# A change to a kernel

A Trainium2 kernel in raw Bass. Each change is traced through the code before it is run; then its result is given, and at the end why.

## The inputs

From the reference program:

~~~python
D_MODEL = 1024
BATCH = 1
SEQ = 128
DEPTH = 2
DEC_BATCH = 1
DEC_SEQ = 256
PAST_LEN = 128
GRID_W = 64
BLOCK_Q = 128
N_HEADS = 8
N_KV_HEADS = 2
HEAD_DIM = 64
Q_PER_KV = N_HEADS // N_KV_HEADS
ATTN_W = N_HEADS * HEAD_DIM
KV_W = N_KV_HEADS * HEAD_DIM
N_FREQ = HEAD_DIM // 4
ROPE_THETA = 10000.0
CHUNK = 128
SGU_GROUPS = 4
SGU_W = 512
SGU_GW = SGU_W // SGU_GROUPS
R_HEADS = 8
R_HEAD = 64
RW = R_HEADS * R_HEAD
LORA_W = 64
LORA_A = 64
LORA_G = 128
CONV_W = 3
DECAY_SCALE = 0.606531
GN_EPS = 64e-5
N_BRANCH = 3
N_EXPERTS = 64
TOP_K = 6
D_EXPERT = 128
D_SHARED = 256
ROUTED_SCALE = 2.5
EPS = 1e-6
IN_SIZES = (ATTN_W, KV_W, KV_W, SGU_W, SGU_W, 3 * RW, 2 * LORA_W, 2 * LORA_A, LORA_G, N_BRANCH * D_MODEL)
N_IN = ATTN_W + 2 * KV_W + 2 * SGU_W + 3 * RW + 2 * LORA_W + 2 * LORA_A + LORA_G + N_BRANCH * D_MODEL
kernel_name = 'hybrid_dit_prefix_ctx_step'
~~~

The reference program's inputs, by name, type and shape:

~~~text
x_prompt: float32 [1, 128, 1024]
x_sample: float32 [1, 256, 1024]
cache_k: float32 [1, 2, 128, 2, 64]
cache_v: float32 [1, 2, 128, 2, 64]
state_wkv: float32 [1, 2, 2, 8, 64, 64]
c: float32 [1, 1024]
c_ctx: float32 [1024]
mod_w: float32 [2, 1024, 6144]
mod_b: float32 [2, 6144]
norm1_g: float32 [2, 1024]
norm2_g: float32 [2, 1024]
w_in: float32 [2, 1024, 6784]
q_norm: float32 [2, 64]
k_norm: float32 [2, 64]
sgu_norm_g: float32 [2, 512]
sgu_ws: float32 [2, 4, 128, 128]
sgu_bs: float32 [2, 4, 128]
rwkv_conv: float32 [2, 3, 1536]
rwkv_w0: float32 [2, 2, 512]
rwkv_w2: float32 [2, 2, 64, 512]
rwkv_a0: float32 [2, 2, 512]
rwkv_a2: float32 [2, 2, 64, 512]
rwkv_g2: float32 [2, 128, 512]
rwkv_k_k: float32 [2, 512]
rwkv_k_a: float32 [2, 512]
rwkv_r_k: float32 [2, 8, 64]
rwkv_ln_g: float32 [2, 512]
rwkv_ln_b: float32 [2, 512]
proj_attn: float32 [2, 512, 1024]
proj_sgu: float32 [2, 512, 1024]
proj_rwkv: float32 [2, 512, 1024]
w_out: float32 [2, 1024, 1024]
router_w: float32 [2, 1024, 64]
router_bias: float32 [2, 64]
exp_gate: float32 [2, 64, 1024, 128]
exp_up: float32 [2, 64, 1024, 128]
exp_down: float32 [2, 64, 128, 1024]
sh_gate: float32 [2, 1024, 256]
sh_up: float32 [2, 1024, 256]
sh_down: float32 [2, 256, 1024]
~~~

## The kernel

This version passes the check below. Parts that the changes do not touch are left out, as marked.

~~~python
from contextlib import ExitStack
import numpy as np
import concourse.bass as bass
from concourse import mybir
F32 = mybir.dt.float32
F32R = mybir.dt.float32r
U32 = mybir.dt.uint32
ALU = mybir.AluOpType
ACT = mybir.ActivationFunctionType
AX = mybir.AxisListType.X
P = 128
D = 1024
KD = D // P
# ... lines 14 to 18 left out
HD = 64
QT = 4
DECAY = 0.606531
# ... lines 22 to 25 left out
SLOTS = 2
SLOT_W = KD * 3 * P
C_MOD = 0
MOD_A, MOD_B = 6, 10
C_IN = C_MOD + MOD_A
C_MODB = C_IN + 10
C_MERGE = C_MODB + MOD_B
# ... lines 33 to 39 left out
    at, out = 0, {}
# ... lines 41 to 44 left out
MAT, N_MAT = offsets([("sgu_ws", 512), ("w2", 512), ("a2", 512), ("g2", 512), ("router", KD * N_EXP),
                      ("ctx_kT", P), ("ctx_v", P), ("state0", 512)])
VEC, N_VEC = offsets([("g1", KD), ("g2n", KD), ("mod_b", 48), ("qn", 1), ("kn", 1), ("sgu_g", 4),
                      ("conv", 36), ("w0", 8), ("a0", 8), ("k_k", 4), ("k_a", 4), ("r_k", 4),
# ... lines 49 to 53 left out
CVW = 386
CV_AT = [0, 129, 257]
LEVELS = 7
# ... lines 57 to 59 left out
SCANS = [(0, 0), (1, 0), (0, 1), (1, 2), (0, 2), (1, 1)]
def program(nc, xT, weights, params, rows, consts, yT, new_k, new_v, new_s, depth=DEPTH):
    combine_dram = nc.dram_tensor("combine", (N_EXP + SHARED, T), F32).ap()
    with ExitStack() as ctx:
# ... lines 64 to 82 left out
        small = sb("small", [P, 64])
        epscol = sb("epscol", [P, 4])
        ps = ctx.enter_context(nc.psum_tensor("ps", [P, 8, 512], F32))
# ... lines 86 to 89 left out
        def v_(name, i=0, n=1):
            return vec[:, VEC[name] + i:VEC[name] + i + n]
        def m_(name, n=512):
            return mat[:, MAT[name]:MAT[name] + n]
# ... lines 94 to 96 left out
        def at(off, *shape):
            n = int(np.prod(shape))
            assert off + n <= ARENA, (off, shape)
            a = arena[:, off:off + n]
            if len(shape) == 2:
                a = a.rearrange("p (a b) -> p a b", a=shape[0])
            if len(shape) == 3:
                a = a.rearrange("p (a b c) -> p a b c", a=shape[0], b=shape[1])
            return a
# ... lines 106 to 110 left out
        XW, XA, XG = (at(i * T, T) for i in range(3))
# ... lines 112 to 128 left out
        RS1 = at(A0 + 8 * T, T)
        H1 = at(A0 + 9 * T, KD, T)
        CV = at(ARENA - 12 * CVW, 12, CVW)
        B1 = A0
        KK = at(B1, QT, CVW); B1 += QT * CVW
        VTM = at(B1, NT, 512); B1 += NT * 512
        KS = at(B1, QT, CVW); B1 += QT * CVW
# ... lines 136 to 156 stand in the diff
        E_SQ = at(E0, QT, T)
        E_RS = at(E0 + 4 * T, QT, T)
        E_B = at(E0 + 8 * T, QT, T)
        MG_hi = rounded("MG_hi", 0, KD, T)
        MG_lo = rounded("MG_lo", 8 * T, KD, T)
        GT = at(16 * T, 2, 3, T)
# ... lines 163 to 191 left out
        def lsem(name):
            s = sem(name)
            layer_sems.append(s)
            return s
        slot_filled = [lsem(f"slot{s}_filled") for s in range(SLOTS)]
        slot_taken = [lsem(f"slot{s}_taken") for s in range(SLOTS)]
        hi_ready, parts_used = lsem("hi_ready"), lsem("parts_used")
        e_hi, e_lo, e_down, e_prod, e_hid_hi = (lsem(n) for n in ("e_hi", "e_lo", "e_down", "e_prod", "e_hid_hi"))
        mod_row_filled, mod_row_ready, modb_filled, modb_ready = (
            lsem(n) for n in ("mod_row_filled", "mod_row_ready", "modb_filled", "modb_ready"))
# ... lines 202 to 206 left out
        raw_zeroed = lsem("raw_zeroed")
        qsq_ready, qsq_summed, qroot_ready, qk_normed = (lsem(n) for n in ("qsq_ready", "qsq_summed", "qroot_ready", "qk_normed"))
        rot_filled, qk_ready = lsem("rot_filled"), lsem("qk_ready")
        kout_filled, kout_ready, kv_written = lsem("kout_filled"), lsem("kout_ready"), lsem("kv_written")
        s_filled, s_max, p_exp, p_ready = (lsem(n) for n in ("s_filled", "s_max", "p_exp", "p_ready"))
        pt_filled, pt_ready, pv_filled, oattn_ready = (lsem(n) for n in ("pt_filled", "pt_ready", "pv_filled", "oattn_ready"))
# ... lines 213 to 219 stand in the diff
        block_ready = lsem("block_ready")
        y_filled, y_ready, xy_filled, inv_ready = (lsem(n) for n in ("y_filled", "y_ready", "xy_filled", "inv_ready"))
        sh_ready, r_filled, r_ready, u_filled, u_ready = (lsem(n) for n in ("sh_ready", "r_filled", "r_ready", "u_filled", "u_ready"))
        os_filled, os_ready = lsem("os_filled"), lsem("os_ready")
        state_written = lsem("state_written")
        state_ready = lsem("state_ready")
# ... lines 226 to 264 left out
        def take_lo(eng, do, m):
            eng.wait_ge(hi_ready, m + 1)
            n = raw_of(m)
            do(eng.tensor_tensor(W_lo[m % 2][:, :], slot[n % SLOTS][:, :], W_hi[m % 2][:, :].bitcast(F32), ALU.subtract),
               slot_taken[n % SLOTS], n // SLOTS + 1)
        @block.sync
        def _(eng):
            eng.dma_start(con[:, :], consts).then_inc(const_landed, 16)
            eng.dma_start(X[:, :, :], xT.rearrange("(k p) t -> p k t", p=P)).then_inc(const_landed, 16)
            with eng.Fori(0, depth) as layer:
# ... lines 275 to 283 left out
                eng.dma_start(row[:, :], rows[bass.ds(layer, 1), :].to_broadcast([P, N_ROW])).then_inc(par_landed, 16)
                with eng.Fori(1, N_CHUNKS // SLOTS) as i:
                    for s in range(SLOTS):
                        eng.wait_ge(slot_taken[s], i)
# ... lines 288 to 296 left out
        def _(eng):
            do0 = InOrder(eng, pool_ready)
            for i, v in enumerate((EPS, 1e-12, GN_EPS, 0.0)):
# ... lines 300 to 305 left out
            with eng.Fori(0, depth) as layer:
# ... lines 307 to 310 left out
                for n, (d, c) in enumerate(SCANS):
                    for lv in range(LEVELS):
                        for g in range(2):
                            eng.wait_ge(gram_ready, 8 * n + 4 * g + 4)
                            if n or lv:
                                eng.wait_ge(y_filled, 2 * LEVELS * n + 2 * lv + g - 1)
                            if lv == 1:
                                eng.wait_ge(inv_ready, 2 * LEVELS * n + g + 1)
                            m = CON["level"] + (d * LEVELS + lv) * P
                            do(eng.tensor_tensor(BL[:, g, :].rearrange("p (u t) -> p u t", u=4),
                                                 G[:, 4 * g:4 * g + 4, 0:P],
                                                 con[:, None, m:m + P].to_broadcast([P, 4, P]), ALU.mult), block_ready)
                eng.wait_ge(ct_written, 16)
                def weight_rows(i):
                    for s in range(SLOTS):
                        eng.dma_start(CBC[:, s, :], combine_dram[bass.ds(i * SLOTS + s, 1), :]
                                      .to_broadcast([P, T])).then_inc(row_landed[s], 16)
# ... lines 328 to 334 left out
        def _(eng):
# ... lines 336 to 339 left out
            with eng.Fori(0, depth) as layer:
                do = InOrder(eng, act_step)
                def norm_input(squares, SQ, summed, root, RS):
                    do(eng.activation(SQ[:, :, :], X[:, :, :], ACT.Square), squares)
                    eng.wait_ge(summed, 1)
                    do(eng.activation(RS, ps[:, 1, 0:T], ACT.Sqrt, bias=epscol[:, 0:1], scale=1.0 / D), root)
                def mod_rows(c, bank):
                    eng.wait_ge(mod_row_filled, c + 1)
                    do(eng.activation(mod_row[:, c % 2, :], ps[0:2, bank, 0:3 * P], ACT.Copy), mod_row_ready)
                for c in range(MOD_A):
                    mod_rows(c, 2 + c % 2)
# ... lines 351 to 353 left out
                for c in range(10):
                    if c == 4:
                        for j in range(5):
                            eng.wait_ge(qsq_summed, j + 1)
                            do(eng.activation(RS5[:, j, :], ps[:, 4 + j % 4, 0:T], ACT.Sqrt, bias=epscol[:, 0:1],
                                              scale=1.0 / HD), qroot_ready)
                    for n, dst, func in zip(Z_ACT, (XG, XW, XA), (ACT.Sigmoid, ACT.Tanh, ACT.Copy)):
# ... lines 361 to 372 left out
                for u in range(24 + 2):
                    if u < 24:
# ... lines 375 to 378 left out
                        do(eng.activation(PM[:, u % 3, 0:n], ps[:, 4 + u % 3, 0:n], ACT.Exp,
                                          bias=att_small[:, 1, u:u + 1], scale=HD ** -0.5,
# ... lines 381 to 391 left out
                for t in range(NT):
                    do(eng.activation(SSQ, SV[:, t, :], ACT.Square, accum_out=small[:, t:t + 1]))
                do(eng.activation(small[:, 4:7], small[:, 0:3], ACT.Sqrt, bias=epscol[:, 0:1], scale=1.0 / 512), sv_root)
                eng.wait_ge(kksq_ready, 1)
                for j in range(QT):
                    eng.wait_ge(kk_summed, j + 1)
                    do(eng.activation(G[:, 4 + j, 0:CVW - 1], ps[:, 4 + j, 0:CVW - 1], ACT.Sqrt, bias=epscol[:, 1:2]), kk_root)
# ... lines 399 to 428 stand in the diff
                                          ps[:, b, 0:QT * HD].rearrange("p (j i) -> p j i", j=QT), ACT.Copy), r_ready)
                    eng.wait_ge(u_filled, n + 1)
                    do(eng.activation(USB, ps[:, 3, :], ACT.Copy, scale=-1.0), u_ready)
                eng.dma_start(new_s[bass.ds(layer, 1), :, :].rearrange("l p n -> (l p) n"),
                              SOUT.rearrange("p d n -> p (d n)")).then_inc(state_written, 16)
                for j in range(QT):
                    eng.wait_ge(gn_summed, QT + j + 1)
                    do(eng.activation(E_RS[:, j, :], ps[:, 4 + j, 0:T], ACT.Sqrt, bias=epscol[:, 2:3], scale=1.0 / HD), gn_root)
# ... lines 437 to 440 left out
                for n in range(KD):
                    for b in range(3):
# ... lines 443 to 445 left out
                        do(eng.activation(GT[:, n % 2, b, :], ps[:, b, 0:T], ACT.Sigmoid), g_ready)
# ... lines 447 to 452 left out
                do(eng.activation(SC, ps[:, 0, 0:NT * N_EXP].rearrange("p (t e) -> p t e", t=NT), ACT.Sigmoid), score_ready)
# ... lines 454 to 456 left out
                def hi_part(i, s, part, used, count):
# ... lines 458 to 462 left out
                    o = slice(part * D, (part + 1) * D)
# ... lines 464 to 487 left out
        def _(eng):
            eng.wait_ge(const_landed, 32)
            with eng.Fori(0, depth) as layer:
                do = InOrder(eng, dve_step)
                def sum2(out, a, b, op=ALU.add, s=None):
# ... lines 493 to 495 left out
                def add_mod_b(a, b, bank, col, s=None):
                    do(eng.tensor_tensor(mod[:, a:b, :], ps[:, bank, col:col + 2 * (b - a)].rearrange("p (m g) -> p m g", g=2),
                                         v_("mod_b", a, b - a)[:, :, None].to_broadcast([P, b - a, 2]), ALU.add), s)
                def amplitude(i, g, m):
                    do(eng.tensor_scalar(amp[:, i, :, :], mod[:, m * KD:(m + 1) * KD, :], 1.0, None, ALU.add))
                    do(eng.tensor_tensor(amp[:, i, :, :], amp[:, i, :, :],
                                         v_(g, 0, KD)[:, :, None].to_broadcast([P, KD, 2]), ALU.mult))
                add_mod_b(0, 3 * MOD_A, 0, 0)
                amplitude(0, "g1", 1)
                def modulated(i, shift, root, RS, H, ready):
                    eng.wait_ge(root, 1)
                    do(eng.reciprocal(RS, RS))
                    do(eng.tensor_tensor(H, X[:, :, :], RS[:, None, :].to_broadcast([P, KD, T]), ALU.mult))
                    for g, (a, b) in enumerate(GROUPS):
                        for k in range(KD):
                            do(eng.tensor_scalar(H[:, k, a:b], H[:, k, a:b], amp[:, i, k, g:g + 1],
                                                 mod[:, shift * KD + k, g:g + 1], ALU.mult, ALU.add))
                    do(eng.tensor_copy(H_hi[:, :, :], H), ready)
                    do(eng.tensor_tensor(H_lo[:, :, :], H, H_hi[:, :, :].bitcast(F32), ALU.subtract), ready)
# ... lines 515 to 517 left out
                def out_of(n, dst, src):
                    eng.wait_ge(z_filled, n + 1)
                    do(eng.tensor_copy(dst, src), z_dve)
                for c in range(10):
                    for n in Z_OF[c]:
                        bank = ps[:, n % 4, :]
                        if n < 5:
                            out_of(n, QK[:, n, :], bank[:, 0:T])
                        elif n == 5:
                            out_of(n, VT, bank[:, 0:T].rearrange("p (t n) -> p t n", t=NT))
                        elif n < 10:
                            out_of(n, SU[:, n - 6, :], bank[:, 0:T])
                        elif n < 13:
                            out_of(n, SV[:, n - 10, 0:256], bank[:, 0:256])
                        elif n < 16:
                            out_of(n, SV[:, n - 13, 256:512], bank[:, 0:256])
                        elif n not in Z_ACT:
# ... lines 535 to 537 left out
                            do(eng.tensor_copy(RAW[:, n - 17, 1:1 + CTX], bank[:, 0:CTX]))
                            do(eng.tensor_copy(RAW[:, n - 17, 2 + CTX:2 + T], bank[:, CTX:T]), z_dve)
# ... lines 540 to 544 left out
                do(eng.scalar_tensor_tensor(QK[:, 0:4, :], QK[:, 0:4, :], v_("qn"), RS5[:, 0:4, :], ALU.mult, ALU.mult))
                do(eng.scalar_tensor_tensor(QK[:, 4, :], QK[:, 4, :], v_("kn"), RS5[:, 4, :], ALU.mult, ALU.mult), qk_normed)
# ... lines 547 to 551 left out
                do(eng.tensor_tensor(QK[:, :, CTX:T], SQ5[:, :, CTX:T], ROT5, ALU.add), qk_ready)
                for u in range(24 + 9):
                    if u < 24:
# ... lines 555 to 557 left out
                        do(eng.tensor_scalar(att_small[:, 1, u:u + 1], att_small[:, 0, u:u + 1], -HD ** -0.5, None,
# ... lines 559 to 571 left out
                do(eng.reciprocal(small[:, 8:11], small[:, 4:7]))
                for t in range(NT):
                    do(eng.tensor_scalar(SV[:, t, :], SV[:, t, :], small[:, 8 + t:9 + t], None, ALU.mult), sv_normed)
                for g in range(4):
                    eng.wait_ge(sgu_filled, g + 1)
                    do(eng.scalar_tensor_tensor(SGT, ps[:, g % 2, 0:T].rearrange("p (t i) -> p t i", t=NT),
                                                v_("sgu_g", g),
                                                row[:, None, ROW["sgu_b"] + g * P:ROW["sgu_b"] + (g + 1) * P]
                                                .to_broadcast([P, NT, P]), ALU.mult, ALU.add), sgu_drained)
                    do(eng.tensor_tensor(o_sgu[:, g, :], SGT.rearrange("p t i -> p (t i)"), SU[:, g, :], ALU.mult))
                for j in range(12):
                    w = [v_("conv", i * 12 + j) for i in range(3)]
                    o = CV[:, j, 0:CVW - 1]
                    do(eng.tensor_scalar(o, RAW[:, j, 0:385], w[0], None, ALU.mult))
                    do(eng.scalar_tensor_tensor(o, RAW[:, j, 1:386], w[1], o, ALU.mult, ALU.add))
                    do(eng.scalar_tensor_tensor(o, RAW[:, j, 2:387], w[2], o, ALU.mult, ALU.add), cv_ready)
                R_, K_, V_ = CV[:, 0:4, :], CV[:, 4:8, :], CV[:, 8:12, :]
                W1 = CVW - 1
                for j in range(QT):
                    do(eng.tensor_scalar(KK[:, j, 0:W1], K_[:, j, 0:W1], v_("k_k", j), None, ALU.mult))
                do(eng.tensor_tensor(G[:, 0:4, 0:W1], KK[:, :, 0:W1], KK[:, :, 0:W1], ALU.mult), kksq_ready)
# ... lines 593 to 605 stand in the diff
                        do(eng.tensor_tensor_scan(dst, one, src, 0.0, ALU.mult, ALU.add))
# ... lines 607 to 638 stand in the diff
                            k = 2 * LEVELS * n + 2 * lv + g + 1
                            if lv == 0:
                                eng.wait_ge(y_filled, k)
                                eye = ident[:, None, :].to_broadcast([P, 4, P])
                                do(eng.tensor_tensor(XG4[:, :, 0, :], eye, ps[:, g, :].rearrange("p (u t) -> p u t", u=4), ALU.subtract))
                                do(eng.tensor_tensor(XG4[:, :, 1, :], eye, BL[:, g, :].rearrange("p (u t) -> p u t", u=4),
                                                     ALU.subtract), inv_ready)
                            elif lv < LEVELS - 1:
                                eng.wait_ge(xy_filled, 2 * (LEVELS - 1) * n + 2 * (lv - 1) + g + 1)
                                do(eng.tensor_tensor(XG4, XG4, ps[:, 4 + 2 * g:6 + 2 * g, :].rearrange(
                                    "p a (u x t) -> p (a u) x t", u=2, x=2), ALU.subtract), inv_ready)
                            else:
# ... lines 651 to 656 stand in the diff
                    do(eng.tensor_copy(O_, src)) if first else do(eng.tensor_tensor(O_, O_, src, ALU.add))
                    to = (SOUT if c == 0 else SL)[:, d, :].rearrange("p (j i) -> p j i", j=QT)
                    src = ps[:, 5, 0:QT * HD].rearrange("p (j i) -> p j i", j=QT)
# ... lines 660 to 666 stand in the diff
                    do(eng.scalar_tensor_tensor(E_B[:, j, :], ps[:, j, 0:T], -1.0 / HD, E_B[:, j, :], ALU.mult, ALU.add))
                do(eng.tensor_tensor(E_SQ, E_B, E_B, ALU.mult), gn_ready)
                eng.wait_ge(gn_root, QT)
                do(eng.reciprocal(E_RS, E_RS))
                do(eng.tensor_tensor(E_B, E_B, E_RS, ALU.mult))
                for j in range(QT):
                    do(eng.tensor_scalar(E_B[:, j, :], E_B[:, j, :], v_("ln_g", j), v_("ln_b", j), ALU.mult, ALU.add), gn_done)
                for j in range(QT):
                    for (a, b), o in zip(GROUPS, (0, 129)):
                        do(eng.scalar_tensor_tensor(E_SQ[:, j, a:b], R_[:, j, o:o + b - a], v_("r_k", j),
                                                    KS[:, j, o:o + b - a], ALU.mult, ALU.mult), bonus_ready)
                for j in range(QT):
# ... lines 679 to 681 left out
                    do(eng.tensor_tensor(E_B[:, j, :], E_B[:, j, :], E_RS[:, j, :], ALU.add))
# ... lines 683 to 687 left out
                for n in range(KD):
# ... lines 689 to 692 left out
                    do(eng.tensor_tensor(MT[:, 0, :], MT[:, 0, :], MT[:, 1, :], ALU.add))
                    do(eng.tensor_tensor(MT[:, 0, :], MT[:, 0, :], MT[:, 2, :], ALU.add))
                    do(eng.tensor_copy(MG_hi[:, n, :], MT[:, 0, :]))
                    do(eng.tensor_tensor(MG_lo[:, n, :], MT[:, 0, :], MG_hi[:, n, :].bitcast(F32), ALU.subtract), mg_ready)
                    take_lo(eng, do, S_MERGE + n + 2)
                amplitude(1, "g2n", 4)
                def residual(n, gate, src, s):
                    for g, (a, b) in enumerate(GROUPS):
                        do(eng.scalar_tensor_tensor(X[:, n, a:b], src[:, a:b], mod[:, gate * KD + n, g:g + 1],
                                                    X[:, n, a:b], ALU.mult, ALU.add), s)
# ... lines 703 to 709 left out
                do(eng.tensor_tensor(BI, SC, row[:, None, ROW["router_b"]:ROW["router_b"] + N_EXP]
                                     .to_broadcast([P, NT, N_EXP]), ALU.add))
# ... lines 712 to 715 left out
                for t in range(NT):
                    do(eng.tensor_tensor(EQ, c_("iota", N_EXP)[:, None, :].to_broadcast([P, TOP_K, N_EXP]),
                                         TOPF[:, t, 0:TOP_K, None].to_broadcast([P, TOP_K, N_EXP]), ALU.is_equal))
                    do(eng.tensor_reduce(CB[:, t, :], EQ.rearrange("p k e -> p e k"), AX, ALU.add))
                do(eng.tensor_tensor(CB, CB, SC, ALU.mult))
                do(eng.tensor_reduce(small[:, 24:27], CB, AX, ALU.add))
                do(eng.reciprocal(small[:, 28:31], small[:, 24:27]))
                for t in range(NT):
                    do(eng.tensor_scalar(CB[:, t, :], CB[:, t, :], small[:, 28 + t:29 + t], ROUTED_SCALE,
# ... lines 725 to 727 left out
                def lo_part(i, s, part):
                    o = slice(part * D, (part + 1) * D)
                    eng.wait_ge(e_hi, (i * SLOTS + s) * 3 + part + 1)
                    eng.tensor_tensor(W_lo[s][:, o], slot[s][:, o], W_hi[s][:, o].bitcast(F32), ALU.subtract)\
                       .then_inc(slot_taken[s] if part == 2 else e_lo, 1)
                def dve_expert(i, s, split=True):
# ... lines 734 to 749 left out
                    eng.tensor_tensor(HID_lo[:, s, :], TS[:, s, :], HID_hi[:, s, :].bitcast(F32), ALU.subtract)\
# ... lines 751 to 770 left out
        def _(eng):
            eng.wait_ge(const_landed, 32)
            eng.wait_ge(csil_ready, 1)
            with eng.Fori(0, depth) as layer:
                owed = []
                def release(n):
                    owed.append(parts_used)
                def matmul(*args, **kw):
                    mm = eng.matmul(*args, **kw)
                    if owed:
                        mm.then_inc(owed.pop(0), 1)
                    return mm
                def parts(m):
                    n = raw_of(m)
                    eng.wait_ge(slot_taken[n % SLOTS], n // SLOTS + 1)
                    return tuple(w[m % 2][:, :].rearrange("p (k n) -> p k n", k=KD) for w in (W_hi, W_lo))
                def product(out, w, act, k_n=KD, swap=False):
                    n = 0
                    for k in range(k_n):
                        for a_, b_ in ((1, 0), (0, 1), (0, 0)):
                            x, y = w[a_](k), act[b_](k)
# ... lines 792 to 804 stand in the diff
                        mm = matmul(ps[:, bank, col + 2 * m:col + 2 * m + 2], mod_row[:, c % 2, m * P:(m + 1) * P],
                                    ident[0:2, 0:2], start=True, stop=True)
                    return mm
                for c in range(MOD_A):
                    mod_chunk(c, 2 + c % 2)
                    if c:
                        mod_turn(c - 1, 0, 6 * (c - 1))
                mod_turn(MOD_A - 1, 0, 6 * (MOD_A - 1)).then_inc(mod_filled, 1)
# ... lines 813 to 833 left out
                for c in range(10):
# ... lines 835 to 850 left out
                    else:
                        for m, n in enumerate(Z_OF[c]):
                            z_tile(n, w, m * P)
                    release(S_IN + c)
                    if c == 3:
                        eng.drain().then_inc(owed.pop(0), 1)
# ... lines 857 to 861 left out
                eng.drain().then_inc(owed.pop(0), 1)
# ... lines 863 to 871 left out
                units = [(j, hh, t) for j in range(QT) for hh in range(2) for t in range(NT)]
                def scores(u):
                    j, hh, t = units[u]
                    r = slice(hh * HD, (hh + 1) * HD)
# ... lines 876 to 881 left out
                    else:
                        matmul(ps[:, b, 0:P], q, m_("ctx_kT", P)[r, :], start=True, stop=True)
# ... lines 884 to 893 left out
                def values(u):
                    j, hh, t = units[u]
                    r = slice(hh * HD, (hh + 1) * HD)
                    eng.wait_ge(pt_ready, u + 1)
                    if j >= 2 and hh == 0 and t == 0:
                        eng.wait_ge(oattn_ready, j - 1)
                    v = [VT[:, 0, r]] if t == 0 else [m_("ctx_v", P)[:, r], VT[:, 1, r], VT[:, 2, r]]
                    for kb, vb in enumerate(v):
# ... lines 902 to 913 left out
                for g in range(4):
                    if g >= 2:
                        eng.wait_ge(sgu_drained, g - 1)
                    for t in range(NT):
                        mm = matmul(ps[:, g % 2, t * P:(t + 1) * P], SV[:, t, g * P:(g + 1) * P],
                                        m_("sgu_ws")[:, g * P:(g + 1) * P], start=True, stop=True)
                    mm.then_inc(sgu_filled, 1)
                eng.wait_ge(sgu_drained, 4)
                eng.wait_ge(kksq_ready, 1)
                for j in range(QT):
                    matmul(ps[:, 4 + j, 0:CVW - 1], heads, G[:, j, 0:CVW - 1], start=True, stop=True).then_inc(kk_summed, 1)
                for c in range(NT):
                    for j in range(QT):
# ... lines 927 to 950 stand in the diff
                            mm = eng.transpose(ps[:, b, j * P:(j + 1) * P], src[:, j, :], ident)
                    mm.then_inc(tm_filled, 1)
                    for u in range(8):
# ... lines 954 to 963 stand in the diff
                            k = 2 * LEVELS * n + 2 * lv + g
                            eng.wait_ge(block_ready, k + 1)
                            if lv >= 1:
                                eng.wait_ge(inv_ready, k - 1)
                            if lv >= 2:
                                eng.wait_ge(y_ready, 2 * (LEVELS - 1) * n + 2 * (lv - 2) + g + 1)
                            for q in range(4):
# ... lines 971 to 976 stand in the diff
                            k = 2 * (LEVELS - 1) * n + 2 * (lv - 1) + g
                            eng.wait_ge(y_ready, k + 1)
                            if lv == 1:
                                eng.wait_ge(gram_ready, 8 * n + 8)
                            for q in range(4):
                                u, y = 4 * g + q, YS[:, g, q * P:(q + 1) * P]
                                if lv < LEVELS - 1:
# ... lines 984 to 989 left out
                    eng.wait_ge(tm_ready, 2 * n + 2)
                    eng.wait_ge(y_ready, 2 * (LEVELS - 1) * (n + 1))
                    if c:
                        eng.wait_ge(sh_ready, len([x for x in SCANS[:n + 1] if x[1]]))
                    for u in range(8):
                        j, hh = u // 2, half[u % 2]
                        out = ps[:, (2, 0)[u % 2], j * HD:(j + 1) * HD]
                        vt = VTM[:, c, u * HD:(u + 1) * HD]
                        if c:
                            matmul(out, AR[hh, j, 0:P], SH[hh, j, :], start=True, stop=False)
                        mm = matmul(out, G[:, u, 2 * P:3 * P], vt, start=(c == 0), stop=True)
# ... lines 1001 to 1006 stand in the diff
                    mm.then_inc(u_filled, 1)
                    eng.wait_ge(u_ready, n + 1)
                    for u in range(8):
                        j, hh = u // 2, half[u % 2]
                        o = slice(u * HD, (u + 1) * HD)
                        out = ps[hh, 4, j * P:(j + 1) * P]
                        if c:
                            matmul(out, SH[hh, j, :], AR[hh, j, P:2 * P], start=True, stop=False)
                        matmul(out, USB[:, o], G[:, u, P:2 * P], start=(c == 0), stop=False)
                        matmul(out, VTM[:, c, o], G[:, u, 3 * P:4 * P], start=False, stop=True)
                    for u in range(8):
                        j, hh = u // 2, half[u % 2]
                        o = slice(u * HD, (u + 1) * HD)
                        out = ps[hh, 5, j * HD:(j + 1) * HD]
                        matmul(out, BTM[:, o], USB[:, o], start=True, stop=False)
                        mm = matmul(out, KTM[:, o], VTM[:, c, o], start=False, stop=True)
                    mm.then_inc(os_filled, 1)
# ... lines 1024 to 1032 left out
                for j in range(QT):
                    matmul(ps[:, 4 + j, 0:T], m_("g2")[:, j * P:(j + 1) * P], XG, start=True, stop=True).then_inc(gn_summed, 1)
                for n in range(KD):
# ... lines 1036 to 1048 left out
                    for b, o in enumerate((o_attn, o_sgu, o_rwkv)):
# ... lines 1050 to 1053 left out
                    if odd:
                        owed.append(slot_taken[raw % SLOTS])
# ... lines 1056 to 1069 left out
                for t in range(NT):
                    for k in range(KD):
                        mm = matmul(ps[:, 0, t * N_EXP:(t + 1) * N_EXP], H2[:, k, t * P:(t + 1) * P],
                                        m_("router")[:, k * N_EXP:(k + 1) * N_EXP], start=(k == 0), stop=(k == KD - 1))
# ... lines 1074 to 1079 left out
                def half_of(s, bank, part):
                    w = tuple(lambda k, x=x: x[s][:, part * D + k * P:part * D + (k + 1) * P] for x in (W_hi, W_lo))
                    return product(ps[:, bank, 0:T], w, tokens(0, T))
                def down(s, start, stop):
                    for t in range(NT):
                        for h in range(2):
                            o = slice(2 * D + h * 512, 2 * D + (h + 1) * 512)
                            for n, (x, w) in enumerate(((HID_lo, W_hi), (HID_hi, W_lo), (HID_hi, W_hi))):
# ... lines 1088 to 1090 left out
                def pe_expert(i, s, start=False):
                    e, (j, q) = i * SLOTS + s, ((i, 0) if s == 1 else (i - 1, 1))
                    first = isinstance(e, int) and e == 0
                    eng.wait_ge(e_lo, e * 2 + 1)
                    if not first:
# ... lines 1096 to 1098 left out
                    if not first:
                        eng.wait_ge(e_prod, e)
                    half_of(s, 7, 1).then_inc(e_up, 1)
                    if not first:
                        eng.wait_ge(e_hid, e)
                        eng.wait_ge(slot_taken[q], j + (C_EXP // SLOTS + 1))
# ... lines 1105 to 1111 left out
                eng.wait_ge(slot_taken[1], C_EXP // SLOTS + ROUNDS)
# ... lines 1113 to 1121 left out
def constants():
# ... lines 1123 to 1127 left out
    put("heads", (i[:, None] // HD == i[None] // HD))
    put("ones", np.ones((P, P)))
    f = HD // 4
# ... lines 1131 to 1143 left out
    for d in range(2):
# ... lines 1145 to 1147 left out
        for lv in range(LEVELS):
            b = 1 << lv
            put("level", strict & (s_ // (2 * b) == t_ // (2 * b)) & (s_ // b != t_ // b), (d * LEVELS + lv) * P)
    put("iota", np.broadcast_to(np.arange(N_EXP), (P, N_EXP)))
    return out
def lay_out(a):
# ... lines 1154 to 1159 left out
    for l in range(L):
        for n in range(16):
            W[l, C_MOD + n if n < MOD_A else C_MODB + n - MOD_A] = by_k(a["mod_w"][l][:, n * 384:(n + 1) * 384], 3).reshape(P, -1)
# ... lines 1163 to 1165 left out
        q = q.reshape(D, 2, 4, HD).transpose(0, 2, 1, 3).reshape(D, 512)
# ... lines 1167 to 1170 left out
        pa = a["proj_attn"][l].reshape(2, 4, HD, D).transpose(1, 0, 2, 3).reshape(512, D)
# ... lines 1172 to 1193 left out
    mat("w2", a["rwkv_w2"].reshape(L, P, 512))
    mat("a2", a["rwkv_a2"].reshape(L, P, 512))
# ... lines 1196 to 1199 left out
    s = a["state_wkv"][0].reshape(L, 2, 4, 2, HD, HD)
    mat("state0", s.transpose(0, 3, 5, 1, 2, 4).reshape(L, P, 512))
# ... lines 1202 to 1208 left out
    vec("w0", a["rwkv_w0"].reshape(L, 8, P))
    vec("a0", a["rwkv_a0"].reshape(L, 8, P))
    for name, src in (("k_k", "rwkv_k_k"), ("k_a", "rwkv_k_a"), ("r_k", "rwkv_r_k"), ("ln_g", "rwkv_ln_g"), ("ln_b", "rwkv_ln_b")):
        vec(name, a[src].reshape(L, 4, P))
# ... lines 1213 to 1218 left out
def kernel(**inputs):
# ... lines 1220 to 1229 left out
    kv = (1, DEPTH, CTX, 2, HD)
# ... lines 1231 to 1234 left out
~~~

## The check

Each version is built for the chip and then run in the instruction-level simulator with its race detector on. The run must end, and the outputs must be finite and agree with the reference within bounds. A version can fail by a data race, a semaphore race, a deadlock, NaN or inf, wrong values, a read of memory that it has not written, or a refusal by the build. The simulator fills memory that was never written with NaN and refuses most reads of bytes that still belong to an earlier tile.

## Change 1, to the kernel above

~~~diff
--- before.py
+++ after.py
@@ -136,21 +136,20 @@
         SG = at(B1, QT, P); B1 += 512
         SA = at(B1, QT, P); B1 += 512
         CUM = at(B1, QT, P); B1 += 512
-        CX = at(B1, QT, P); B1 += 512
-        EP = at(B1, QT, P); B1 += 512
         BE = at(B1, QT, P); B1 += 512
-        AR = at(B1, QT, 2 * P); B1 += 1024
+        ARS = at(B1, 2, QT * 2 * P); B1 += 2048
+        AR2 = [ARS[:, i, :].rearrange("p (j t) -> p j t", j=QT) for i in range(2)]
+        BTM = at(B1, 512); B1 += 512
         KTM = at(B1, 512); B1 += 512
-        KA, BTM = SG, EP.rearrange("p j t -> p (j t)")
+        KA = SG
         G = at(B1, 8, 512); B1 += 4096
         XX = at(B1, 8, 2, P); B1 += 2048
         BL = at(B1, 2, 512); B1 += 1024
         YS = at(B1, 2, 512); B1 += 1024
         SH = at(B1, QT, HD); B1 += 256
-        SL = at(B1, 2, QT * HD); B1 += 512
+        SL = m_("state0").rearrange("p (d n) -> p d n", d=2)
         SOUT = at(B1, 2, QT * HD); B1 += 512
-        HALF = at(B1, QT); B1 += 4
-        EH = at(B1, QT); B1 += 4
+        HALF, EH2 = small[:, 32:36], (small[:, 36:40], small[:, 40:44])
         assert B1 <= ARENA - 12 * CVW, (B1, ARENA - 12 * CVW)
         RSB, USB = YS[:, 0, :], YS[:, 1, :]
         E0 = A0 + 2 * QT * CVW + NT * 512
@@ -213,7 +212,8 @@
         sv_summed, sv_root, sv_normed, sgu_filled, sgu_drained = (lsem(n) for n in ("sv_summed", "sv_root", "sv_normed", "sgu_filled", "sgu_drained"))
         cv_ready, kksq_ready, kk_summed, kk_root, kk_ready = (lsem(n) for n in ("cv_ready", "kksq_ready", "kk_summed", "kk_root", "kk_ready"))
         vtm_filled, vtm_ready = lsem("vtm_filled"), lsem("vtm_ready")
-        wa_filled, gate_ready, cum_ready, exp_ready, px_ready = (lsem(n) for n in ("wa_filled", "gate_ready", "cum_ready", "exp_ready", "px_ready"))
+        wa_filled, decay_ready, rate_ready, cum_ready, exp_ready = (
+            lsem(n) for n in ("wa_filled", "decay_ready", "rate_ready", "cum_ready", "exp_ready"))
         keys_ready = lsem("keys_ready")
         tm_filled, tm_ready = lsem("tm_filled"), lsem("tm_ready")
         gram_filled, gram_ready = lsem("gram_filled"), lsem("gram_ready")
@@ -399,30 +399,44 @@
                 for c in range(NT):
                     eng.wait_ge(vtm_filled, c + 1)
                     do(eng.activation(VTM[:, c, :], ps[:, c, :], ACT.Copy), vtm_ready)
+                def decays(n):
+                    d = SCANS[n][0]
+                    eng.wait_ge(wa_filled, n + 1)
+                    for j in range(QT):
+                        do(eng.activation(SG[:, j, :], ps[:, 2, j * P:(j + 1) * P], ACT.Sigmoid,
+                                          bias=v_("w0", d * 4 + j)), decay_ready)
+                def rates(n):
+                    d = SCANS[n][0]
+                    for j in range(QT):
+                        do(eng.activation(SA[:, j, :], ps[:, 3, j * P:(j + 1) * P], ACT.Sigmoid,
+                                          bias=v_("a0", d * 4 + j)), rate_ready)
+                def exponentials(n):
+                    AR = AR2[n % 2]
+                    eng.wait_ge(cum_ready, n + 1)
+                    do(eng.activation(AR[:, :, 0:P], AR[:, :, 0:P], ACT.Exp, scale=-DECAY))
+                    do(eng.activation(AR[:, :, P:2 * P], CUM, ACT.Exp, scale=-DECAY))
+                    do(eng.activation(CUM, CUM, ACT.Exp, scale=DECAY))
+                    do(eng.activation(EH2[n % 2], HALF, ACT.Exp, scale=-DECAY), exp_ready)
+                decays(0)
+                rates(0)
+                exponentials(0)
                 for n, (d, c) in enumerate(SCANS):
-                    eng.wait_ge(wa_filled, n + 1)
-                    if n:
-                        eng.wait_ge(os_filled, n)
-                    for j in range(QT):
-                        do(eng.activation(SG[:, j, :], ps[:, 0, j * P:(j + 1) * P], ACT.Sigmoid,
-                                          bias=v_("w0", d * 4 + j)))
-                    for j in range(QT):
-                        do(eng.activation(SA[:, j, :], ps[:, 1, j * P:(j + 1) * P], ACT.Sigmoid,
-                                          bias=v_("a0", d * 4 + j)), gate_ready)
-                    eng.wait_ge(cum_ready, n + 1)
-                    do(eng.activation(EP, CUM, ACT.Exp, scale=-DECAY))
-                    do(eng.activation(CUM, CUM, ACT.Exp, scale=DECAY))
-                    do(eng.activation(CX, CX, ACT.Exp, scale=-DECAY))
-                    do(eng.activation(EH, HALF, ACT.Exp, scale=-DECAY), exp_ready)
-                    for c2 in range(2 * n, min(2 * n + 2, MOD_B)):
-                        mod_rows(MOD_A + c2, 6 + c2 % 2)
                     eng.wait_ge(tm_filled, n + 1)
                     do(eng.activation(BTM, ps[:, 2, :], ACT.Copy), tm_ready)
                     do(eng.activation(KTM, ps[:, 3, :], ACT.Copy), tm_ready)
+                    more = n + 1 < len(SCANS)
+                    if more:
+                        decays(n + 1)
                     for lv in range(1, LEVELS):
                         for g in range(2):
                             eng.wait_ge(y_filled, 2 * LEVELS * n + 2 * lv + g + 1)
                             do(eng.activation(YS[:, g, :], ps[:, g, :], ACT.Copy), y_ready)
+                        if more and lv == 1:
+                            rates(n + 1)
+                        if more and lv == 2:
+                            exponentials(n + 1)
+                        if 2 * n < MOD_B and lv in (4, 5):
+                            mod_rows(MOD_A + 2 * n + lv - 4, lv - 2)
                     eng.wait_ge(r_filled, n + 1)
                     for hh, b in enumerate((2, 0)):
                         do(eng.activation(RSB.rearrange("p (j h i) -> p j h i", j=QT, h=2)[:, :, hh, :],
@@ -593,13 +607,11 @@
                 eng.wait_ge(kk_root, 4)
                 do(eng.reciprocal(G[:, 4:8, 0:W1], G[:, 4:8, 0:W1]))
                 do(eng.tensor_tensor(KK[:, :, 0:W1], KK[:, :, 0:W1], G[:, 4:8, 0:W1], ALU.mult), kk_ready)
-                do(eng.tensor_copy(SL, m_("state0").rearrange("p (d n) -> p d n", d=2)))
                 do(eng.tensor_scalar(small[:, 16:20], v_("k_a", 0, 4), -1.0, 1.0, ALU.mult, ALU.add))
-                for n, (d, c) in enumerate(SCANS):
-                    a, b = CV_AT[c], CV_AT[c] + P
-                    first = c not in [x[1] for x in SCANS[:n]]
-                    eng.wait_ge(gate_ready, 4 * n + 4)
+                def sum_decays(n):
+                    d, AR = SCANS[n][0], AR2[n % 2]
                     for j in range(QT):
+                        eng.wait_ge(decay_ready, 4 * n + j + 1)
                         src, dst, one = SG[:, j, :], CUM[:, j, :], ones
                         if d:
                             src, dst, one = src[:, ::-1], dst[:, ::-1], one[:, ::-1]
@@ -607,32 +619,40 @@
                     last = CUM[:, :, 0:1] if d else CUM[:, :, P - 1:P]
                     do(eng.tensor_scalar(HALF[:, :, None], last, 0.5, None, ALU.mult))
                     do(eng.tensor_tensor(CUM, CUM, HALF[:, :, None].to_broadcast([P, QT, P]), ALU.subtract))
-                    do(eng.tensor_tensor(CX, CUM, SG, ALU.subtract), cum_ready)
+                    do(eng.tensor_tensor(AR[:, :, 0:P], CUM, SG, ALU.subtract), cum_ready)
+                def scale_queries(n):
+                    a, AR = CV_AT[SCANS[n][1]], AR2[n % 2]
+                    eng.wait_ge(rate_ready, 4 * n + 4)
                     eng.wait_ge(exp_ready, n + 1)
-                    do(eng.tensor_tensor(AR[:, :, 0:P], KK[:, :, a:b], CX, ALU.mult))
-                    do(eng.tensor_tensor(AR[:, :, P:2 * P], R_[:, :, a:b], EP, ALU.mult))
+                    do(eng.tensor_tensor(AR[:, :, 0:P], KK[:, :, a:a + P], AR[:, :, 0:P], ALU.mult))
+                    do(eng.tensor_tensor(AR[:, :, P:2 * P], R_[:, :, a:a + P], AR[:, :, P:2 * P], ALU.mult))
                     do(eng.tensor_tensor(BE, SA, CUM, ALU.mult))
-                    do(eng.tensor_tensor(BE, BE, KK[:, :, a:b], ALU.mult))
+                    do(eng.tensor_tensor(BE, BE, KK[:, :, a:a + P], ALU.mult))
+                def scale_keys(n):
+                    a = CV_AT[SCANS[n][1]]
                     for j in range(QT):
                         do(eng.tensor_scalar(SA[:, j, :], SA[:, j, :], v_("k_a", j), small[:, 16 + j:17 + j],
                                              ALU.mult, ALU.add))
-                    do(eng.tensor_tensor(SA, SA, K_[:, :, a:b], ALU.mult))
-                    if first:
-                        do(eng.tensor_copy(KS[:, :, a:b], SA))
+                    do(eng.tensor_tensor(SA, SA, K_[:, :, a:a + P], ALU.mult))
+                    if SCANS[n][1] in [x[1] for x in SCANS[:n]]:
+                        do(eng.tensor_tensor(KS[:, :, a:a + P], KS[:, :, a:a + P], SA, ALU.add))
                     else:
-                        do(eng.tensor_tensor(KS[:, :, a:b], KS[:, :, a:b], SA, ALU.add))
+                        do(eng.tensor_copy(KS[:, :, a:a + P], SA))
                     do(eng.tensor_tensor(KA, SA, CUM, ALU.mult), keys_ready)
-                    if 2 * n < MOD_B:
-                        eng.wait_ge(modb_filled, n + 1)
-                        add_mod_b(3 * (MOD_A + 2 * n), 3 * (MOD_A + 2 * n + 2), 5, 0, modb_ready)
-                    if c:
-                        do(eng.tensor_tensor(SH, SL[:, d, :].rearrange("p (j i) -> p j i", j=QT),
-                                             EH[:, :, None].to_broadcast([P, QT, HD]), ALU.mult), sh_ready)
+                def centre_state(n):
+                    do(eng.tensor_tensor(SH, SL[:, SCANS[n][0], :].rearrange("p (j i) -> p j i", j=QT),
+                                         EH2[n % 2][:, :, None].to_broadcast([P, QT, HD]), ALU.mult), sh_ready)
+                sum_decays(0)
+                scale_queries(0)
+                scale_keys(0)
+                for n, (d, c) in enumerate(SCANS):
+                    first = c not in [x[1] for x in SCANS[:n]]
+                    more = n + 1 < len(SCANS)
                     mask = con[:, None, CON["causal"] + d * 2 * P:CON["causal"] + (d + 1) * 2 * P].to_broadcast([P, 2, 2 * P])
                     for u in range(8):
                         eng.wait_ge(gram_filled, 8 * n + u + 1)
                         do(eng.tensor_tensor(G[:, u, :].rearrange("p (a t) -> p a t", a=2),
-                                             ps[:, 4 + u % 4, :].rearrange("p (a t) -> p a t", a=2), mask, ALU.mult), gram_ready)
+                                             ps[:, 4 + (u + 2) % 4, :].rearrange("p (a t) -> p a t", a=2), mask, ALU.mult), gram_ready)
                     for lv in range(LEVELS):
                         for g in range(2):
                             XG4 = XX[:, 4 * g:4 * g + 4, :, :]
@@ -651,6 +671,11 @@
                                 eng.wait_ge(xy_filled, 2 * (LEVELS - 1) * n + 2 * (lv - 1) + g + 1)
                                 do(eng.tensor_tensor(XG4[:, :, 1, :], XG4[:, :, 1, :], ps[:, 4 + 2 * g, :].rearrange(
                                     "p (u t) -> p u t", u=4), ALU.subtract), inv_ready)
+                        if more and 1 <= lv <= 3:
+                            (sum_decays, scale_queries, scale_keys)[lv - 1](n + 1)
+                        if 2 * n < MOD_B and lv == LEVELS - 1:
+                            eng.wait_ge(modb_filled, n + 1)
+                            add_mod_b(3 * (MOD_A + 2 * n), 3 * (MOD_A + 2 * n + 2), 3, 3 * P, modb_ready)
                     eng.wait_ge(os_filled, n + 1)
                     O_ = o_rwkv[:, :, c * P:(c + 1) * P]
                     src = ps[:, 4, :].rearrange("p (j t) -> p j t", j=QT)
@@ -660,7 +685,9 @@
                     if c:
                         do(eng.tensor_tensor(SH, SH, src, ALU.add))
                         src = SH
-                    do(eng.tensor_tensor(to, src, EH[:, :, None].to_broadcast([P, QT, HD]), ALU.mult), state_ready)
+                    do(eng.tensor_tensor(to, src, EH2[n % 2][:, :, None].to_broadcast([P, QT, HD]), ALU.mult), state_ready)
+                    if more and SCANS[n + 1][1]:
+                        centre_state(n + 1)
                 do(eng.tensor_copy(E_B, o_rwkv[:, :, :]), gn_ready)
                 for j in range(QT):
                     eng.wait_ge(gn_summed, j + 1)
@@ -792,13 +819,14 @@
                             mm = matmul(out, *((y, x) if swap else (x, y)), start=(n == 0), stop=(n == 3 * k_n - 1))
                             n += 1
                     return mm
-                def mod_chunk(c, bank):
+                def mod_chunk(c, bank, k0=0, k1=KD):
                     n = C_MOD + c if c < MOD_A else C_MODB + c - MOD_A
                     w = landed(eng, n).rearrange("p (k n) -> p k n", k=KD)
-                    for k in range(KD):
+                    for k in range(k0, k1):
                         mm = matmul(ps[0:2, bank, 0:3 * P], csil[:, k, :], w[:, k, :], start=(k == 0), stop=(k == KD - 1))
-                    mm.then_inc(mod_row_filled, 1)
-                    owed.append(slot_taken[n % SLOTS])
+                    if k1 == KD:
+                        mm.then_inc(mod_row_filled, 1)
+                        owed.append(slot_taken[n % SLOTS])
                 def mod_turn(c, bank, col):
                     eng.wait_ge(mod_row_ready, c + 1)
                     for m in range(3):
@@ -927,24 +955,20 @@
                         mm = eng.transpose(ps[:, c, j * P:(j + 1) * P], CV[:, 8 + j, CV_AT[c]:CV_AT[c] + P], ident)
                     mm.then_inc(vtm_filled, 1)
                 eng.wait_ge(vtm_ready, NT)
+                half = [slice(0, HD), slice(HD, P)]
+                def decay_and_rate(n):
+                    d, c = SCANS[n]
+                    for x, b, name in ((XW, 2, "w2"), (XA, 3, "a2")):
+                        for j in range(QT):
+                            mm = matmul(ps[:, b, j * P:(j + 1) * P], m_(name)[half[d], j * P:(j + 1) * P],
+                                        x[half[d], c * P:(c + 1) * P], start=True, stop=True)
+                    mm.then_inc(wa_filled, 1)
+                decay_and_rate(0)
                 for n, (d, c) in enumerate(SCANS):
-                    r = slice(d * HD, (d + 1) * HD)
-                    half = [slice(0, HD), slice(HD, P)]
-                    if n:
-                        eng.wait_ge(state_ready, n)
-                        eng.wait_ge(u_ready, n)
-                    for x, b, name in ((XW, 0, "w2"), (XA, 1, "a2")):
-                        for j in range(QT):
-                            mm = matmul(ps[:, b, j * P:(j + 1) * P], m_(name)[r, j * P:(j + 1) * P],
-                                            x[r, c * P:(c + 1) * P], start=True, stop=True)
-                    mm.then_inc(wa_filled, 1)
-                    if 2 * n < MOD_B:
-                        for c2 in (2 * n, 2 * n + 1):
-                            mod_chunk(MOD_A + c2, 6 + c2 % 2)
-                        for c2 in (2 * n, 2 * n + 1):
-                            mm = mod_turn(MOD_A + c2, 5, 6 * (c2 % 2))
-                        mm.then_inc(modb_filled, 1)
-                        eng.wait_ge(modb_ready, n + 1)
+                    more = n + 1 < len(SCANS)
+                    AR = AR2[n % 2]
+                    if n == 0:
+                        eng.wait_ge(rate_ready, 4)
                     eng.wait_ge(keys_ready, n + 1)
                     for b, src in ((2, BE), (3, KA)):
                         for j in range(QT):
@@ -954,10 +978,12 @@
                         j, hh = u // 2, half[u % 2]
                         if u == 0:
                             eng.wait_ge(kk_ready, 1)
+                        if u == 2 and n:
+                            eng.wait_ge(state_ready, n)
                         if u >= 4:
                             eng.wait_ge(gram_ready, 8 * n + u - 3)
-                        matmul(ps[:, 4 + u % 4, 0:2 * P], BE[hh, j, :], AR[hh, j, :], start=True, stop=True)
-                        matmul(ps[:, 4 + u % 4, 2 * P:4 * P], KA[hh, j, :], AR[hh, j, :], start=True,
+                        matmul(ps[:, 4 + (u + 2) % 4, 0:2 * P], BE[hh, j, :], AR[hh, j, :], start=True, stop=True)
+                        matmul(ps[:, 4 + (u + 2) % 4, 2 * P:4 * P], KA[hh, j, :], AR[hh, j, :], start=True,
                                    stop=True).then_inc(gram_filled, 1)
                     for lv in range(LEVELS):
                         for g in range(2):
@@ -971,6 +997,18 @@
                                 mm = matmul(ps[:, g, q * P:(q + 1) * P], BL[:, g, q * P:(q + 1) * P],
                                                 ident if lv == 0 else XX[:, 4 * g + q, 0, :], start=True, stop=True)
                             mm.then_inc(y_filled, 1)
+                        if lv == 0 and more:
+                            eng.wait_ge(tm_ready, 2 * n + 2)
+                            decay_and_rate(n + 1)
+                        if 2 * n < MOD_B and 2 <= lv < LEVELS - 1:
+                            c2 = 2 * n + (lv - 2) // 2
+                            if lv == 2:
+                                eng.wait_ge(rate_ready, 4 * n + 8)
+                            mod_chunk(MOD_A + c2, 2 + c2 % 2, lv % 2 * QT, lv % 2 * QT + QT)
+                        if 2 * n < MOD_B and lv == LEVELS - 1:
+                            for c2 in (2 * n, 2 * n + 1):
+                                mm = mod_turn(MOD_A + c2, 3, 3 * P + 6 * (c2 % 2))
+                            mm.then_inc(modb_filled, 1)
                         for g in range(2):
                             if lv == 0:
                                 continue
@@ -1001,6 +1039,8 @@
                     mm.then_inc(r_filled, 1)
                     eng.wait_ge(r_ready, 2 * n + 2)
                     eng.wait_ge(inv_ready, 2 * LEVELS * (n + 1))
+                    if 2 * n < MOD_B:
+                        eng.wait_ge(modb_ready, n + 1)
                     for u in range(8):
                         o = slice(u * HD, (u + 1) * HD)
                         mm = matmul(ps[:, 3, o], XX[:, u, 1, :], RSB[:, o], start=True, stop=True)
~~~

### Trace

1. Hunks in order.
- Layout: `CX`, `EP` removed; `AR` doubled into `AR2[0..1]`; `BTM` gets its own 512; `SL` aliases `mat` "state0"; `HALF`, `EH2` move to `small[:, 32:44]`.
- Semaphores: `gate_ready`, `px_ready` replaced by `decay_ready`, `rate_ready`.
- ACT: `decays` (bank 2), `rates` (bank 3), `exponentials` for scan n+1 run inside scan n; the `os_filled` wait is removed; `mod_rows` reads banks 2, 3 at lv 4, 5.
- DVE: the `SL` copy is removed; `sum_decays`, `scale_queries`, `scale_keys`, `centre_state`; gram banks `4 + (u + 2) % 4`; `add_mod_b` reads bank 3, column 384.
- PE: `mod_chunk` split over k; `decay_and_rate` writes banks 2, 3; the `state_ready` wait moves to u == 2, the `u_ready` wait is removed; `modb_ready` is awaited before U.

2. Space. Removed: 512 + 512 + 512 + 8 = 1544 words. Added: 1024 (`ARS`) + 512 (`BTM`) = 1536. `B1` shrinks by 8 words, so the assert holds. The printed uses of `small` end at `28:31`. `SL` in `mat` is reloaded per layer; the waits around that load are left out.

3. PE start. `decay_and_rate(0)` writes bank 2 after `wait_ge(vtm_ready, NT)`, which covers the ACT reads of banks 0..2. The transposes of scan 0 into banks 2, 3 follow `rate_ready >= 4` and `keys_ready >= 1`; `decays(0)` precedes `rates(0)` under `do`. The definition of `InOrder` is left out; it is taken as ordering each engine's own instructions.

4. Banks 2, 3 through scan n.
- Transposes(n), then ACT copies give `tm_ready = 2n+2`; `decay_and_rate(n+1)` waits for that value.
- `decays(n+1)` waits `wa_filled >= n+2`, raised after both banks are written; `rates(n+1)` follows it.
- lv 2: `rate_ready >= 4n+8` (n=0: 8; n=4: 24, the total of 6 × 4) precedes the `mod_chunk` write to bank 2.
- c2 = 2n at lv 2, 3 (k 0..3, 4..7, bank 2); c2 = 2n+1 at lv 4, 5 (bank 3). `lv % 2 * QT` gives 0, 4, 0, 4. No other `start=True` matmul hits the bank between the halves: Y uses banks 0, 1, and DVE reads XY from 4..7.
- ACT `mod_rows` lv 4: chunk `MOD_A + 2n`, bank 2; lv 5: `MOD_A + 2n + 1`, bank 3. Both match.
- `mod_turn(2n)` writes bank 3 column 384 after `mod_row_ready >= MOD_A + 2n + 1` only, while ACT still has to read bank 3 for chunk 2n+1. Is that a bank conflict? The Y matmuls of lv 6 wait `inv_ready >= k - 1`, which is lv 5's; that does not cover it, so step 5 follows it.

5. ACT order: YS(lv 5, g0), YS(lv 5, g1), `mod_rows(.., 3)`, YS(lv 6). PE order: Y(5), `mod_chunk` end (`mod_row_filled`), XY(5, g0) after `y_ready` of lv 5 g0, XY(5, g1) after lv 5 g1, Y(6, g0), Y(6, g1), then `mod_turn(2n)`. The waits of Y(6), n=0: `block_ready >= 13, 14`; `inv_ready >= 11, 12` (DVE lv 5, resting on `xy_filled`); `y_ready >= 9, 10` (lv 5 copies; lv 1..4 give 8). All of these are raised by or derive from ACT work before `mod_rows` at lv 5. `mod_turn(6, 3, 384)` waits `mod_row_ready >= 7`, raised at lv 4. So the PE write to `ps[:, 3, 384:390]` and the ACT read `ps[0:2, 3, 0:384]` (which raises `mod_row_ready` to 8) have no semaphore between them. The columns are disjoint, but bank 3 and quadrant 0 are shared. The Trainium skill, "PSUM — Partial Sum Buffer", states that two engines on one bank × quadrant collide even at disjoint columns, and that guards go by bank, not address. In the old code the turns went to bank 5 and the rows sat in 6, 7, so this pair is new. Lines 971 to 976 are printed in the diff apart from the `continue` tail and hold no further wait before the turn. The unordered pair exists in every scan n = 0..4. The short ACT copy will usually finish first in time, yet nothing orders it.

6. After the turns. R writes banks 2, 0 after `y_ready >= 12(n+1)`, lv 6 copies, which follow both `mod_rows`. U writes bank 3 after `modb_ready >= n+1`; DVE raises it after `inv_ready` of lv 6 and waits `modb_filled`, raised before XY(6): no cycle. Is `mod_row[:, c % 2]` overwritten under a PE read? `mod_rows` of scan n+1 follows `y_filled` waits on matmuls issued after the turns; "TensorE: Matmul & The Clock Gate" states matmuls end in program order. Closed.

7. Removed `u_ready` wait. Transposes(n+1) write bank 3, read by the `USB` copy; PE waited `u_ready >= n+1` before the output matmuls. Bank 2 was covered by `r_ready >= 2n+2`. Banks 6, 7 at u = 0, 1 were read by DVE under `inv_ready >= 14(n+1)`. Banks 4, 5 first come at u = 2, behind `state_ready >= n`.

8. SBUF overwrites.
- `SG` (= `KA`) by `decays(n+1)`: PE gram(n) reads `KA`; `wa_filled >= n+2` is raised by a matmul issued after gram(n), so those reads are done. `SA` by `rates(n+1)`: the same chain runs back through `keys_ready >= n+1`.
- `BE` by `scale_queries(n+1)`: behind `rate_ready`, same chain.
- `AR2[(n+1) % 2]` by `sum_decays(n+1)`: last read by PE in scan n-1, and DVE passed `os_filled >= n`.
- `HALF`, `CUM`: ACT's reads for n finished before `exp_ready >= n+1`.
- `EH2[(n+1) % 2]`: DVE's reads in scan n-1 precede `cum_ready = n+2`.
- `BTM`, `KTM`: `tm_filled >= n+2` follows the os matmuls of scan n.
- `centre_state(n+1)` follows `os_filled`; `SCANS[0][1] = 0` needs none; `sh_ready` counts 1..4 at n = 2..5 as PE expects. Values: `AR[0:P]` = KK·exp(−DECAY·(CUM−SG)), unchanged.

9. Cycles. ACT `decays(n+1)` needs PE Y(0), which needs only `block_ready` from Pool. `exponentials(n+1)` needs DVE `sum_decays` after lv 1 XY, which needs YS(1), already issued. DVE `scale_queries` at lv 2 needs ACT past YS(2). `mod_rows` lv 4 needs PE lv 3, lv 5 needs PE lv 5's chunk, issued right after Y(5). No cycle among printed lines; the slot release through `owed` rides on the next XY matmul, whose lines are left out.

10. Weighing. Counts, values and SBUF reuse close. The one open pair is step 5: `mod_turn(MOD_A + 2n, 3, 384)` against `mod_rows(MOD_A + 2n + 1, 3)`, unordered on bank 3, first in scan 0 of layer 0. If the detector tracks PSUM by bank it reports a race; if by bytes, the disjoint columns let the run pass. The forecast is a data race on bank 3.

Verdict before the run: it fails with a data race (chance of passing: 36 in 100).

### Result

The version failed with a data race.

~~~text
PsumBankConflict: PSUM bank conflict (core 0): PE WRITE(ps) and the earlier Activation READ(ps) both use PSUM bank 3, partitions 0-31, and nothing orders them: the earlier instruction is Activation instruction #128 and engine PE is only synchronized with Activation instructions through #127.
Prior Instruction I-1072 : ACT Activation wait:S[mod_row_filled]>=8 out=[dt.float32@mod_row_set+384:[[768, 2], [1, 384]]] in=[dt.float32@ps_set+1536:[[4096, 2], [1, 384]], 0, 1, 0] func=ActivationFunctionType.Copy  update:S[mod_row_ready]++1
Current Instruction I-5135 :  PE Matmult wait:S[mod_row_ready]>=7 out=[dt.float32@ps_set+1920:[[4096, 128], [1, 2]]] in=[dt.float32@con_set:[[3408, 2], [1, 2]], dt.float32@mod_row_set:[[768, 2], [1, 128]]] start_tensor_calc=True stop_tensor_calc=True tile_size=(32, 128) tile_position=(0, 0) 
~~~

## Trying a fix

Step 5 found this: the message's PE write at `ps_set+1920` is `mod_turn(6, 3, 384)`, waiting `mod_row_ready` >= 7, and Activation #128 is `mod_rows(7, 3)`. The repair must order both bank 3 turns after that read, hence one wait for `MOD_A + 2 * n + 2`.

~~~diff
--- before.py
+++ after.py
@@ -1007,4 +1007,5 @@
                             mod_chunk(MOD_A + c2, 2 + c2 % 2, lv % 2 * QT, lv % 2 * QT + QT)
                         if 2 * n < MOD_B and lv == LEVELS - 1:
+                            eng.wait_ge(mod_row_ready, MOD_A + 2 * n + 2)
                             for c2 in (2 * n, 2 * n + 1):
                                 mm = mod_turn(MOD_A + c2, 3, 3 * P + 6 * (c2 % 2))
~~~

In scan 0 the wait is for 8, the count that Activation #128 itself raises; later scans follow the same count. No deadlock is expected: ACT reaches that copy after the lv 5 `YS` copies, its `mod_row_filled` comes from PE's lv 5 chunk, and nothing there needs the turn. The count exists in all five scans. The remaining risk is a later fault that the first stop hid, in the next scans, in the SBUF reuse or in left-out lines. Chance of passing: 84 in 100.

The patched version passed the check.

The run confirms the order; the patched version was not run on a chip. The patch cures the fault and keeps the change, giving up the overlap of the first turn with the bank 3 copy. The second turn already waited for `MOD_A + 2 * n + 2`; only the first lacked it. Issuing the second turn first would also do, not run.

## Why change 1 failed

The Trainium skill, "PSUM — Partial Sum Buffer", gives the rule: two engines on one bank × quadrant collide even at disjoint columns. Before the change the turns wrote bank 5 and the rows sat in banks 6 and 7.

On a chip an overlap would raise `PSUM_COLLISION` and can corrupt the read. Whether the two overlap in time is not run.

The trace in hindsight. Step 5 decided it, and its counts hold.

One remark in step 5 is false: "apart from the `continue` tail". The `continue` line is printed in the diff too.

The result settles step 10's doubt: the disjoint columns did not let the run pass, and the message goes by bank and partitions 0-31.

Step 5's "will usually finish first" was a guess, not run. Steps 2, 3 and 9 rested on left-out lines: the `mat` load waits, `InOrder` and the XY matmuls. The patched version passed, so the check found no second fault behind the first.

To carry over. When a change moves a matmul's output into a PSUM bank that ScalarE or VectorE also reads or writes, check that each of their accesses to that bank and quadrant is ordered before or after the matmul, not only the read that produced its own input.
